# A change to a kernel

A Trainium2 kernel in Tile. Each change is traced through the code before it is run; then its result is given, and at the end why.

## The inputs

From the reference program:

~~~python
D_MODEL = 1024
BATCH = 1
SEQ = 1024
DEPTH = 1
N_META = 16
ATTN_WIDTH = D_MODEL // 2
SSM_WIDTH = D_MODEL - ATTN_WIDTH
N_ATTN_HEADS = 4
QK_DIM = ATTN_WIDTH // N_ATTN_HEADS // 2
V_DIM = 2 * QK_DIM
ROT_DIM = QK_DIM // 4
ROPE_THETA = 500000.0
SSM_GROUP = 16
N_SSM_GROUPS = SSM_WIDTH // SSM_GROUP
SSM_STATE = 64
D_FF = -(-8 * D_MODEL // (3 * 256)) * 256
Q_BLOCK = 128
EPS = 1e-6
QK_COLS = N_ATTN_HEADS * QK_DIM
V_COLS = N_ATTN_HEADS * V_DIM
IN_COLS = 4 * QK_COLS + V_COLS + SSM_WIDTH
kernel_name = "hybrid_diffattn_s5_parallel_heads"
_first_inputs = setup_inputs
_narrow_inputs = setup_inputs
~~~

The reference program's inputs, by name, type and shape:

~~~text
x: float32 [1, 1024, 1024]
meta: float32 [16, 1024]
pre_mix_g: float32 [1, 1024]
w_in: float32 [1, 1024, 2048]
lambda_q1: float32 [1, 64]
lambda_k1: float32 [1, 64]
lambda_q2: float32 [1, 64]
lambda_k2: float32 [1, 64]
subln_g: float32 [1, 128]
a_re: float32 [1, 32, 64]
a_im: float32 [1, 32, 64]
log_dt: float32 [1, 32]
b_re: float32 [1, 32, 64, 16]
b_im: float32 [1, 32, 64, 16]
c_re: float32 [1, 32, 16, 64]
c_im: float32 [1, 32, 16, 64]
d_skip: float32 [1, 512]
w_glu: float32 [1, 512, 512]
b_glu: float32 [1, 512]
ssm_out_g: float32 [1, 512]
w_out: float32 [1, 1024, 1024]
post_mix_g: float32 [1, 1024]
pre_ffn_g: float32 [1, 1024]
w_gate: float32 [1, 1024, 2816]
w_up: float32 [1, 1024, 2816]
w_down: float32 [1, 2816, 1024]
post_ffn_g: float32 [1, 1024]
~~~

## The kernel

This version passes the check below. Parts that the changes do not touch are left out, as marked.

~~~python
from contextlib import ExitStack
import numpy as np
import concourse.bass as bass
import concourse.tile as tile
from concourse import mybir
F32 = mybir.dt.float32
F32R = mybir.dt.float32r
BF16 = mybir.dt.bfloat16
AF = mybir.ActivationFunctionType
ALU = mybir.AluOpType
AX = mybir.AxisListType
PSUM = bass.MemoryType.PSUM
DRAM = bass.MemoryType.DRAM
P = 128
D = 1024
NX = 1024
NM = 16
L = NX + NM
KC = D // P
NB = NX // P
H = 4
# ... lines 22 to 28 left out
T = 8
NCH = L // T
WC = NCH - 1
class Plan:
# ... lines 33 to 38 left out
        self.clk = {k: 0.0 for k in ("pe", "act", "dve", "pool", "sp", "dma")}
# ... lines 40 to 54 left out
        lo = f0 + sum(s * (c - 1) for s, c in dims if s < 0)
        hi = f0 + sum(s * (c - 1) for s, c in dims if s > 0) + 1
# ... lines 57 to 90 left out
    def mark(self, x, kind, t, e=None):
# ... lines 92 to 111 left out
    def when(self, h):
        _, _, out, src = h
# ... lines 114 to 129 left out
    def tile(self, pool, shape, dtype, tag, name, bufs):
        ring = self.rings.setdefault((pool.name, tag), [])
        old = ring.pop(0) if len(ring) >= bufs else None
        if old is not None:
            self.flush([old])
        t = pool.tile(shape, dtype, tag=tag, name=name, bufs=bufs)
        k = self.tid(t)
        if old is not None:
            self.dead.add(old)
            self.floor[k] = max((m[2] + 0.2 for m in self.marks.pop(old, ())), default=0.0)
        ring.append(k)
        return t
# ... lines 142 to 149 left out
    def call(self, e, m, real, a, kw):
        if e == "sp":
            out, src = kw["out"], kw["in_"]
# ... lines 153 to 202 left out
        self.clk[e] = t + d
        self.last = d
# ... lines 205 to 243 left out
def N(*need):
    return need, "pe"
def W(fn):
    return fn, "pe"
DG = ((), "dve")
def G(eng, *need):
    return need, eng
def f(ap):
    return ap.bitcast(F32)
def build(tc, I, out, dbg=None):
    nc = tc.nc
    plan = Plan()
    plan.dram_in = {ap.tensor.name for ap in I.values()}
    pe, act, dve = Eng(plan, "pe", nc.tensor), Eng(plan, "act", nc.scalar), Eng(plan, "dve", nc.vector)
    pool, sp = Eng(plan, "pool", nc.gpsimd), Eng(plan, "sp", nc.sync)
    T_ = plan.tile
    def act_dma(out, src):
        plan.flush((plan.tid(out), plan.tid(src)))
        nc.scalar.dma_start(out=out, in_=src)
        plan.clk["act"] += 0.5
        plan.sent(out, src, plan.clk["act"])
    def dump(name, ap):
        if dbg is not None and name in dbg:
            plan.flush()
            dbg[name](ap)
    st = ExitStack()
    st.enter_context(tc.manual_schedule())
    cp = st.enter_context(tc.tile_pool(name="cp", bufs=1))
    dr = st.enter_context(tc.tile_pool(name="dr", bufs=1, space=DRAM))
# ... lines 273 to 277 left out
    flag = {}
# ... lines 279 to 284 left out
    def bank(tag, name):
        yield W(lambda: bank_free(tag))
        used = {k[0] for k in held}
        b = min((j for j in slots if j not in used), key=lambda j: plan.last_use(slots[j]))
        t = T_(ps, [P, 512], F32, b, name, 1)
        slots[b] = plan.tid(t)
        held[b, plan.tid(t)] = tag
        yield N(t)
        return t
    def free(t):
        k = [k for k in held if k[1] == plan.tid(t)]
        del held[k[0]]
    def open_pool(es, name, side="left"):
        p = es.enter_context(tc.tile_pool(name=name, bufs=1, side=side, reuse_waits="tile"))
        es.callback(plan.flush)
        return p
    u_d = dr.tile([L, 512], F32, name="u_d")
    v_d = dr.tile([L, 512], F32, name="v_d")
    qk_d = dr.tile([H, L, 256], F32, name="qk_d")
    h_d = dr.tile([NX, D], F32, name="h_d")
    y_d = dr.tile([NX, 512], F32, name="y_d")
    ident = cp.tile([P, P], F32, name="ident")
    identb = cp.tile([P, P], BF16, name="identb")
# ... lines 308 to 313 stand in the diff
    lamv = cp.tile([P, 2], F32, name="lamv")
    nlam = lamv[:, 1:2]
    pool.memset(mhalf, -0.5)
    pool.memset(ones, 1.0)
    pool.memset(lamv, 1.0)
    def rstd(ssq, inv_n, n=P, w=1, tag="ms"):
        ms = T_(sm, [P, 2], F32, tag, tag, 12)[:, :w]
# ... lines 321 to 327 left out
    def split(hi, lo, src, eng=None):
        act.copy(hi, src)
        (eng or dve).tensor_tensor(lo, src, f(hi), ALU.subtract)
    h_es, x_es, ao_es = ExitStack(), ExitStack(), ExitStack()
    s_es, sp_es, qs_es, us_es, gl_es = (ExitStack() for _ in range(5))
    ao = open_pool(ao_es, "ao")
    hp = open_pool(h_es, "hp")
    gp = open_pool(s_es, "gp", "right")
    ytok = gp.tile([P, T, 512], F32, name="ytok")
    pp = open_pool(sp_es, "pp", "right")
    xp = open_pool(x_es, "xp", "right")
    tp = open_pool(qs_es, "tp")
    gmix = xp.tile([P, D], F32, name="gmix")
    hT = {}
    w_in = I["w_in"][0].rearrange("(kc p) c -> p kc c", p=P)
    def load_x(b):
        xb = T_(xp, [P, D], F32, "x", f"x{b}", 5)
        sp.dma_start(out=xb, in_=I["x"][0, b * P:(b + 1) * P, :])
        return xb
    def norm(xb, n=P):
        junk = T_(xp, [P, D], F32, "jx", "junk", 2)
        ssq = col("ssq")
        act.activation(junk[:n], xb[:n], AF.Square, accum_out=ssq[:n])
        r = yield from rstd(ssq, 1.0 / D, n)
        yield G("dve", r)
        dve.scalar_tensor_tensor(xb[:n], xb[:n], r[:n], gmix[:n], ALU.mult, ALU.mult)
    def transpose_h(xb, b):
        hi = T_(hp, [P, KC, P], F32R, "hT", f"hTh{b}", 16)
        lo = T_(hp, [P, KC, P], F32R, "hT", f"hTl{b}", 16)
        for k4 in range(2):
            yield N(xb)
            t = yield from bank("t", "xT")
            for j in range(4):
                k = 4 * k4 + j
                pe.transpose(t[:, j * P:(j + 1) * P], xb[:, k * P:(k + 1) * P], ident)
            ks = slice(4 * k4, 4 * k4 + 4)
            split(hi[:, ks, :], lo[:, ks, :], t.rearrange("p (k c) -> p k c", k=4))
            free(t)
        hT[b] = hi, lo
# ... lines 367 to 378 left out
    x_t, xn, raws = {}, {}, []
# ... lines 380 to 389 left out
        sp.dma_start(out=x_t["m"][:NM], in_=I["meta"])
# ... lines 391 to 410 left out
        raw = T_(hp, [P, 2, 256], F32, "wraw", "wraw", 3)
# ... lines 412 to 470 left out
    def proj_stream():
        for gi, g in enumerate(groups):
            ws = []
# ... lines 474 to 502 left out
    def ev_stream():
        for n in range(len(groups) * 5):
# ... lines 505 to 530 left out
            if bp == 3:
                flag[g] = True
        h_es.close()
        flag["proj"] = True
    MAGIC = 12582912.0
    def exp_acc(dst, x, pl, pf):
        w = dst.shape[1:]
        def tmp(n, dt=F32):
            return pl.tile([P] + list(w), dt, tag=f"{pf}_{n}", name=f"{pf}_{n}")
# ... lines 540 to 543 left out
        dve.tensor_scalar(k, k, MAGIC, None, ALU.subtract)
# ... lines 545 to 560 left out
        dve.tensor_scalar(k1, k1, MAGIC, None, ALU.subtract)
        dve.tensor_tensor(k, k, k1, ALU.subtract)
# ... lines 563 to 569 left out
    def chunks(n):
# ... lines 571 to 574 left out
        for i in range(c):
            w = base if i < c - 1 else m - o
            r.append((o, w))
            o += w
        return r
    def prep_stream():
        yield W(lambda: 0 in hT)
        maskf = tp.tile([P, P], F32, name="maskf")
# ... lines 583 to 588 stand in the diff
        sp.dma_start(out=nat[:, 0, :], in_=I["a_re"][0].rearrange("(r g) p -> r (g p)", g=2))
        sp.dma_start(out=nat[:, 1, :], in_=I["a_im"][0].rearrange("(r g) p -> r (g p)", g=2))
        ldn = tp.tile([NPR, 2], F32, name="ldn")
        sp.dma_start(out=ldn, in_=I["log_dt"][0].rearrange("(r g) -> r g", g=2))
        ldb = tp.tile([NPR, 2, 64], F32, name="ldb")
        dve.tensor_copy(ldb, ldn[:, :, None].to_broadcast([NPR, 2, 64]))
        dn = tp.tile([NG, 16], F32, name="dn")
        sp.dma_start(out=dn, in_=I["d_skip"][0].rearrange("(g i) -> g i", i=16))
        bre = tp.tile([P, NPR, 16], F32, name="bre")
        bim = tp.tile([P, NPR, 16], F32, name="bim")
        sp.dma_start(out=bre, in_=I["b_re"][0].rearrange("(r g) p i -> (g p) r i", g=2))
        sp.dma_start(out=bim, in_=I["b_im"][0].rearrange("(r g) p i -> (g p) r i", g=2))
        cn = tp.tile([P, 4, 2, 2, 64], F32, name="cn")
        for ri, n in enumerate(("c_re", "c_im")):
            src = I[n][0].rearrange("(t g) h p -> (g h) t p", t=4)
            sp.dma_start(out=cn[:, :, 0, ri, :], in_=src)
            sp.dma_start(out=cn[:, :, 1, 1 - ri, :], in_=src)
        yield N(nat, ldb, dn)
        t = yield from bank("t", "parT")
        for j, src in enumerate((nat[:, 0, :], nat[:, 1, :], ldb.rearrange("r g p -> r (g p)"))):
            pe.transpose(t[:, j * NPR:(j + 1) * NPR], src, ident[:NPR, :NPR])
        pe.transpose(t[0:16, 64:64 + NG], dn, ident[:NG, :NG])
# ... lines 611 to 614 left out
        free(t)
        CY = [pp.tile([P, NG, 16], F32, name=f"CY{v}") for v in range(2)]
        yield N(cn)
        for v in range(2):
            t = yield from bank("t", "cT")
            for q in range(4):
                pe.transpose(t[:, q * P:(q + 1) * P], cn[:, q, v].rearrange("p a b -> p (a b)"), ident)
# ... lines 622 to 627 left out
            free(t)
        def small(name, pl=tp):
            return pl.tile(W16, F32, name=name)
# ... lines 631 to 684 left out
        def cmul(eng, dr_, di_, ar, ai, br, bi, shape, pl, tag, bufs=1):
# ... lines 686 to 729 left out
        for n in (1, 2, 4):
            lo = 2 if n == 1 else n + 1
            w = 1 if n == 1 else n
            src = slice(1, 1 + w)
# ... lines 734 to 776 left out
        S.update(up=up, r8=r8)
        def tables(hf, eng):
            qs = slice(8 * hf, 8 * hf + 8)
# ... lines 780 to 868 left out
    S, st1, stU, stX, tabs = {"y": 0, "w": 0, "u": 0}, {}, {}, {}, {}
    def tt(eng, o, a, b, op):
        eng.tensor_tensor(o, a, b, op)
    def ssm_u_stream():
# ... lines 873 to 875 left out
        def load(un):
            uq = T_(up, [P, T, 64], F32, "uq", "uq", 1)
            sp.dma_start(out=uq, in_=u_v[:, :, 64 * un:64 * un + 64])
            return uq
# ... lines 880 to 963 left out
    def ssm_stream():
# ... lines 965 to 985 left out
        for half in range(2):
            raw = T_(lp, [P, 2, 512], F32, "wgr", "wgr", 2)
            sp.dma_start(out=raw, in_=I["w_glu"][0].rearrange("(k p) c -> p k c", p=P)[:, 2 * half:2 * half + 2, :])
            wg.append((lp.tile([P, 2, 512], F32R, name=f"wgh{half}"), lp.tile([P, 2, 512], F32R, name=f"wgl{half}"), raw))
        sp.dma_start(out=bglu, in_=I["b_glu"][0].partition_broadcast(P))
        sp.dma_start(out=gsm, in_=I["ssm_out_g"][0].partition_broadcast(P))
        for hi, lo, raw in wg:
# ... lines 993 to 998 left out
    def glu_stream():
# ... lines 1000 to 1012 left out
        for t_ in range(T):
# ... lines 1014 to 1019 left out
            z = yield from bank("s", "z")
# ... lines 1021 to 1026 left out
            zq.append((t_, z))
    def gate_stream():
        for n in range(T):
            yield W(lambda: len(zq) > 0 and len(z2q) < 2)
            lp, wg, bglu, gsm = S["lp"]
# ... lines 1032 to 1036 left out
            free(z)
            yield G("act", zs)
            act.activation(zs, zs, AF.Tanh, scale=0.5)
            yield G("dve", zs)
            dve.scalar_tensor_tensor(y, zs, 1.0, y, ALU.add, ALU.mult)
            zq.pop(0)
            z2q.append((y, zs))
    def ynorm_stream():
        for n in range(T):
            yield W(lambda: len(z2q) > 0)
            lp, wg, bglu, gsm = S["lp"]
# ... lines 1048 to 1054 left out
            sp.dma_start(out=y_d.rearrange("(c t) h -> t c h", t=T)[n], in_=y)
            z2q.pop(0)
        dump("yn", ytok)
        gl_es.close()
        s_es.close()
        flag["ssm"] = True
    a_es = ExitStack()
    K, Q, V, E_, A, SC, KV = {}, {}, {}, {}, {}, {}, {}
    at = None
    def kv_stream():
        nonlocal at
# ... lines 1066 to 1106 stand in the diff
                q = T_(at, [P, 3, 512], F32R, "Q", "Q", 2)
                yield G("act", t)
                act.activation(q[0:64, 0, :], t[0:64], AF.Copy, scale=SCALE)
                act.activation(q[64:128, 1, :], t[64:128], AF.Copy, scale=SCALE)
                act.activation(q[64:128, 0, :], t[0:64], AF.Copy, scale=SCALE)
                act.activation(q[0:64, 1, :], t[64:128], AF.Copy, scale=SCALE)
                yield G("dve", q)
                dve.scalar_tensor_tensor(q[0:64, 2, :], t[0:64], SCALE, f(q[0:64, 0, :]), ALU.mult, ALU.subtract)
# ... lines 1115 to 1132 stand in the diff
        for _ in range(n):
            e_free.append(len(e_pool))
            e_pool[len(e_pool)] = pool_
    def e_done(t):
        e_free.append(e_of[plan.tid(t)])
    SP = {"n": 0, "p": 0, "e": 0, "o": 0}
# ... lines 1139 to 1145 stand in the diff
            yield from attn_scores(h, K[h], Q[h, i // 4], i)
            SP["n"] = n + 1
    def fin_stream():
        for h, i in todo:
            yield W(lambda: (h, i) in SC)
            yield from attn_fin(h, i)
    def attn_scores(h, K, Q, i):
        q = Q[:, :, (i % 4) * P:(i % 4) * P + P]
        n = NM + (i + 1) * P
        d0 = NM + i * P
        ch = chunks(n)
        nc_ = len(ch)
        nmx = T_(at, [P, 2, 3], F32, "nmx", "nmx", 5)[:, :, :nc_]
        ls = T_(at, [P, 2, 3], F32, "ls", "ls", 5)[:, :, :nc_]
        E = []
        for br in range(2):
            e = min(e_free, key=lambda j: plan.last_use(e_last.get(j)))
            e_free.remove(e)
            E.append(T_(e_pool[e], [P, L], F32, f"e{e}", f"E{br}", 1))
            e_of[plan.tid(E[br])] = e
            e_last[e] = plan.tid(E[br])
        for ci, (o, w0) in enumerate(ch):
            for br in range(2):
                Kb = K[br]
                half = slice(br * 64, br * 64 + 64)
                w = w0
                s = yield from bank("s", "s")
                yield N(Q, *K)
# ... lines 1174 to 1181 left out
                act.activation(E[br][:, o:o + w], s[:, :w], AF.Exp, bias=m, scale=1.0,
                               accum_out=ls[:, br, ci:ci + 1])
                free(s)
        SC[h, i] = E, nmx, ls, ch, n
    def attn_fin(h, i):
# ... lines 1187 to 1190 left out
        if nc_ > 1:
            nm = T_(at, [P, 2], F32, "nm", "nm", 5)
            yield G("dve", nmx)
            dve.tensor_reduce(nm, nmx, axis=AX.X, op=ALU.min)
            fac = T_(at, [P, 2, 3], F32, "fac", "fac", 5)[:, :, :nc_]
            yield G("pool", nm)
            tt(pool, fac, nm[:, :, None].to_broadcast(sh), nmx, ALU.subtract)
# ... lines 1198 to 1201 left out
            lsum = T_(at, [P, 2], F32, "lsum", "lsum", 5)
# ... lines 1203 to 1206 left out
            cf = T_(at, [P, 2, 3], F32, "cf", "cf", 5)[:, :, :nc_]
            tt(pool, cf, fac, lamv[:, :, None].to_broadcast(sh), ALU.mult)
        r = T_(at, [P, 2], F32, "rl", "rl", 5)
        yield G("dve", lsum)
        dve.reciprocal(r, lsum)
        co = T_(at, [P, 2, 3], F32, "co", "co", 5)[:, :, :nc_]
        yield G("pool", r)
        tt(pool, co, cf, r[:, :, None].to_broadcast(sh), ALU.mult)
        cf = co
        yield G("pool", cf)
        for ci, (o, w) in enumerate(ch):
            w = min(w, n - o)
            pool.tensor_scalar(E[0][:, o:o + w], E[0][:, o:o + w], cf[:, 0, ci:ci + 1], 0.0, ALU.mult, ALU.add)
        yield G("dve", E[0])
        for ci, (o, w) in enumerate(ch):
            w = min(w, n - o)
            dve.scalar_tensor_tensor(E[0][:, o:o + w], E[1][:, o:o + w], cf[:, 1, ci:ci + 1], E[0][:, o:o + w],
                                     ALU.mult, ALU.add)
# ... lines 1225 to 1232 stand in the diff
            i = 2 * p_
            yield W(lambda: (h, i + 1) in A and h in V)
            A2 = A[h, i], A[h, i + 1]
            v, vm = V[h]
            kbs = list(range(-1, i + 2))
            pv, pend = None, None
            def av(a_, ks):
                for jj, kb in enumerate(ks):
                    yield N(a_)
                    n_ = NM if kb < 0 else P
                    vh, vl = (vm[:, 0], vm[:, 1]) if kb < 0 else (v[:, 0, kb], v[:, 1, kb])
                    cs = slice(jj * 256, jj * 256 + 256)
# ... lines 1245 to 1247 left out
            for g0 in range(0, len(kbs), 2):
                ks = kbs[g0:g0 + 2]
                yield N(*A2)
                t = yield from bank("t", "aT")
                a_ = T_(at, [P, 2, 512], F32R, "A", "AT", 3)
                w = len(ks) * 256
                z0 = None
                for jj, kb in enumerate(ks):
                    c0 = 0 if kb < 0 else NM + kb * P
                    for bi in range(2):
# ... lines 1258 to 1261 left out
                        pe.transpose(t[:, o:o + P], A2[bi][:, c0:c0 + P], ident)
                yield G("act", t)
                for lo_, hi_ in ((0, w),) if z0 is None else ((0, z0), (z0 + P, w)):
                    if hi_ > lo_:
                        split(a_[:, 0, lo_:hi_], a_[:, 1, lo_:hi_], t[:, lo_:hi_])
                free(t)
                if z0 is not None:
                    pool.memset(f(a_[:, :, z0:z0 + P]), 0.0)
                if pend is not None:
                    if pv is None:
                        yield W(lambda: len(pvq) < 1)
                        yield N(pend[0])
                        pv = (yield from bank("v", "pv"))[:, 0:256]
                    yield N(pend[0])
                    yield from av(*pend)
                pend = a_, ks
            for a_ in (A.pop((h, i)), A.pop((h, i + 1))):
                e_done(a_)
            yield N(pend[0])
            yield from av(*pend)
            SP["p"] = n + 1
            pvq.append(pv)
    def ot_stream():
        for n, (h, p_) in enumerate(pairs):
            yield W(lambda: len(pvq) > 0 and ("w" in wp and len(oq) < 1 or SP["o"] < OQ))
            pv = pvq[0]
            direct = "w" in wp and len(oq) < 1
            sq = T_(ao, [P, 256], F32, "sq", "sq", 1)
            yield G("act", pv)
            if direct:
                oT = T_(ao, [P, 2, 256], F32R, "oT", "oT", 2)
                act.activation(oT[:, 0, :], pv, AF.Copy, scale=g08)
                act.activation(sq, pv, AF.Square)
                yield G("dve", oT)
                dve.scalar_tensor_tensor(oT[:, 1, :], pv, g08, f(oT[:, 0, :]), ALU.mult, ALU.subtract)
            else:
                oT = T_(at, [P, 256], F32, "ov", "ov", OQ)
                SP["o"] += 1
                act.activation(oT, pv, AF.Copy, scale=g08)
                act.activation(sq, pv, AF.Square)
            free(pvq.pop(0))
            yield N(sq)
            t = yield from bank("t", "ssq")
            for bi in range(2):
                pe.matmul(t[:, bi:bi + 1], lhsT=sq[:, bi * P:(bi + 1) * P], rhs=ones, start=True, stop=True)
            rs = yield from rstd(t[:, 0:2], 1.0 / P, P, 2, "rs")
# ... lines 1308 to 1328 stand in the diff
            raw = raws.pop(0)
            yield G("act", raw)
            pl, tag, nb = (wt, "wo", NWT) if k < 4 else (ws, "woy", 8)
            hi = T_(pl, [P, D], F32R, tag, "woh", nb)
            lo = T_(pl, [P, D], F32R, tag, "wol", nb)
            split(hi, lo, raw)
            wo[k] = hi, lo
        yield W(lambda: wp.get("y", 0) >= T)
        ws_es.close()
# ... lines 1338 to 1343 stand in the diff
            hi = T_(wt, [P, D], F32R, "wo", "woh", NWT)
# ... lines 1345 to 1365 stand in the diff
            yield G("act", t)
            split(mT[:, 0], mT[:, 1], t.rearrange("p (k c) -> p k c", k=4))
            free(t)
            for cc in range(2):
                yield W(lambda: 7 in wo)
                yield N(mT, *wo[7])
                cs = slice(cc * 512, cc * 512 + 512)
                t = yield from bank("m", "mix")
                for k in range(4):
                    yield N()
                    hi, lo = wo[4 + k]
                    pe.matmul(t, lhsT=mT[:, 0, k, :], rhs=hi[:, cs], start=(k == 0), stop=False)
                    pe.matmul(t, lhsT=mT[:, 0, k, :], rhs=lo[:, cs], start=False, stop=False)
                    pe.matmul(t, lhsT=mT[:, 1, k, :], rhs=hi[:, cs], start=False, stop=(k == 3))
# ... lines 1380 to 1382 left out
                else:
                    begun.add((t_, cc))
                    act.copy(part[t_][:, cs], t)
                free(t)
            wp["y"] = t_ + 1
    def omix_stream():
        for n, (h, p_) in enumerate(pairs):
            yield W(lambda: len(oq) > 0 and h in wo)
            h, p_, oT, rs, direct = oq[0]
            hi, lo = wo[h]
            if not direct:
                ov = oT
                oT = T_(ao, [P, 2, 256], F32R, "oT", "oT", 2)
                yield G("act", ov)
                split(oT[:, 0], oT[:, 1], ov)
                SP["o"] -= 1
            for bi in range(2):
                t_ = 2 * p_ + bi
                qs = slice(bi * P, bi * P + P)
                for cc in range(2):
                    yield N(oT, hi, lo)
                    cs = slice(cc * 512, cc * 512 + 512)
                    t = yield from bank("m", "mix")
                    pe.matmul(t, lhsT=oT[:, 0, qs], rhs=hi[:, cs], start=True, stop=False)
                    pe.matmul(t, lhsT=oT[:, 0, qs], rhs=lo[:, cs], start=False, stop=False)
                    pe.matmul(t, lhsT=oT[:, 1, qs], rhs=hi[:, cs], start=False, stop=True)
                    yield N()
                    if (t_, cc) in begun and "a2" in wp and max(plan.clk["act"], plan.clk["pool"] - 0.6) + DY < plan.clk["dve"]:
                        mx = T_(wp["a2"], [P, 512], F32, "mx", "mx", 2)
                        yield G("act", t, rs)
                        act.activation(mx, t, AF.Copy, scale=rs[:, bi:bi + 1])
                        yield G("pool", mx, part[t_])
                        pool.tensor_tensor(part[t_][:, cs], mx, part[t_][:, cs], ALU.add)
                    elif (t_, cc) in begun:
                        yield G("dve", t, rs, part[t_])
                        dve.scalar_tensor_tensor(part[t_][:, cs], t, rs[:, bi:bi + 1], part[t_][:, cs],
                                                 ALU.mult, ALU.add)
                    else:
                        begun.add((t_, cc))
                        act.activation(part[t_][:, cs], t, AF.Copy, scale=rs[:, bi:bi + 1])
                    free(t)
# ... lines 1424 to 1431 stand in the diff
    wgv = I["w_gate"][0].rearrange("(k p) f -> p k f", p=P)
    wuv = I["w_up"][0].rearrange("(k p) f -> p k f", p=P)
# ... lines 1434 to 1457 stand in the diff
                xr = T_(om, [P, D], F32, "xr", "xr", 4)
                b = ORD[n + len(xq)]
                sp.dma_start(out=xr, in_=I["x"][0, b * P:(b + 1) * P, :])
                xq.append(xr)
            yield W(lambda: t_ in odone and wp.get("y", 0) > t_ and len(hq) < 2)
            xr = xq.pop(0)
            pt = part[t_]
            ssq = col("ssq")
            yield G("act", pt)
            jk = T_(om, [P, D], BF16, "jk", "jk", 1)
            act.activation(jk, pt, AF.Square, accum_out=ssq)
            r = yield from rstd(ssq, 1.0 / D)
            yield G("dve", r)
            dve.scalar_tensor_tensor(pt, pt, r, gpm, ALU.mult, ALU.mult)
            eng = "pool" if plan.clk["pool"] + 1.2 < plan.clk["dve"] else "dve"
            yield G(eng, pt, xr)
# ... lines 1474 to 1490 stand in the diff
            yield G("act", xr)
            jk = T_(om, [P, D], BF16, "jk", "jk", 1)
# ... lines 1493 to 1522 stand in the diff
            for k4 in range(2):
                yield N(xr)
                t = yield from bank("t", "hT")
                for k in range(4):
# ... lines 1527 to 1534 stand in the diff
            for k in range(KC):
                ks = slice(k * P, k * P + P)
                pe.matmul(t, lhsT=wh[:, ks], rhs=H2[hf][0][:, k, :], start=(k == 0), stop=False)
                pe.matmul(t, lhsT=wh[:, ks], rhs=H2[hf][1][:, k, :], start=False, stop=False)
                pe.matmul(t, lhsT=wl[:, ks], rhs=H2[hf][0][:, k, :], start=False, stop=(k == KC - 1))
            return t
        def act_half(g, u, fh, fl, hf):
            cs = slice(hf * 512, hf * 512 + 512)
            sl = T_(fs, [P, 512], F32, "sl", "sl", 1)
            act.activation(sl, g, AF.Silu)
            dve.tensor_tensor(sl, sl, u, ALU.mult)
            free(g)
            free(u)
            act.copy(fh[:, cs], sl)
            dve.tensor_tensor(fl[:, cs], sl, f(fh[:, cs]), ALU.subtract)
        acc = part
        F1 = ORD[0] // 4
        def down_t(g, fbs, t_):
            tsl = slice(t_ * P, t_ * P + P)
            for cc in range(2):
                cs = slice(cc * 512, cc * 512 + 512)
                t = yield from bank("m", "dn")
                n = len(fbs)
                for i, (fh, fl, (wh, wl)) in enumerate(fbs):
# ... lines 1559 to 1561 left out
                if g == 0:
                    act.copy(acc[t_][:, cs], t)
                else:
                    dve.tensor_tensor(acc[t_][:, cs], t, acc[t_][:, cs], ALU.add)
                free(t)
        def finish(t_, hr, gpf):
            jk = T_(fw, [P, D], F32, "raw", "jkf", 3)
            ssq = col("ssq")
            act.activation(jk, acc[t_], AF.Square, accum_out=ssq)
            ms = T_(sm, [P, 2], F32, "ms", "ms", 12)[:, :1]
            dve.tensor_scalar(ms, ssq, 1.0 / D, EPS, ALU.mult, ALU.add)
            pool.tensor_tensor(ms, ms, mhalf[:, :1], ALU.pow)
            dve.scalar_tensor_tensor(acc[t_], acc[t_], ms, gpf, ALU.mult, ALU.mult)
# ... lines 1575 to 1610 stand in the diff
            yield N()
            u1 = yield from gu_half(wU, 1 - F1)
            act_half(g1, u1, fh, fl, 1 - F1)
            if fb + 1 < NF:
                nU = split_f(ru, "u", eng)
                rd = load_f(I["w_down"][0, fsl(fb + 1), :])
                wG, wU = nG, nU
            fbs.append((fh, fl, wD))
            if fb % 2 == 0 and prev is not None:
                for t_ in range(T):
                    yield N()
                    yield from down_t(fb // 2 - 1, prev, t_)
            if fb % 2 == 1:
                prev, fbs = fbs, []
        gpf = T_(fw, [P, D], F32, "fd", "gpf", 6)
        sp.dma_start(out=gpf, in_=I["post_ffn_g"][0].partition_broadcast(P))
        for t_ in range(T):
            hr = T_(fw, [P, D], F32, "raw", "hrl", 3)
            sp.dma_start(out=hr, in_=h_d[t_ * P:(t_ + 1) * P, :])
            yield from down_t(NF // 2 - 1, prev, t_)
# ... lines 1631 to 1637 stand in the diff
    ])
    for es in (fp_es, f_es, ao_es, wt_es, pt_es):
        es.close()
    st.close()
def consts():
    inv = np.float32(500000.0) ** (-np.arange(0, 16, 2, dtype=np.float32) / np.float32(16))
    pos = np.arange(L, dtype=np.float32)
# ... lines 1645 to 1648 left out
    rc = np.zeros((P, NB + 1, 16), np.float32)
    rs = np.zeros((P, NB + 1, 16), np.float32)
    for b in range(NB):
        rc[:, b] = cc[NM + b * P:NM + (b + 1) * P]
        rs[:, b] = ss[NM + b * P:NM + (b + 1) * P]
    rc[:NM, NB] = cc[:NM]
    rs[:NM, NB] = ss[:NM]
    i = np.arange(P)
    mask = np.where(i[None, :] <= i[:, None], 0.0, -3e38).astype(np.float32)
    return {"ident": np.eye(P, dtype=np.float32), "rope_c": rc, "rope_s": rs, "mask": mask}
_INS = ["x", "meta", "pre_mix_g", "w_in", "lambda_q1", "lambda_k1", "lambda_q2", "lambda_k2", "subln_g",
        "a_re", "a_im", "log_dt", "b_re", "b_im", "c_re", "c_im", "d_skip", "w_glu", "b_glu", "ssm_out_g",
        "w_out", "post_mix_g", "pre_ffn_g", "w_gate", "w_up", "w_down", "post_ffn_g"]
def kernel(**inputs):
# ... lines 1663 to 1666 left out
    for name, a in [(n, np.ascontiguousarray(inputs[n])) for n in _INS] + list(consts().items()):
        arrays[f"in_{name}"] = a
        aps[name] = nc.dram_tensor(f"in_{name}", a.shape, mybir.dt.from_np(a.dtype), kind="ExternalInput").ap()
    out = nc.dram_tensor("out_0", (1, NX, D), F32, kind="ExternalOutput").ap()
# ... lines 1671 to 1674 left out
~~~

## The check

Each version is built for the chip and then run in the instruction-level simulator with its race detector on. The run must end, and the outputs must be finite and agree with the reference within bounds. A version can fail by a data race, a semaphore race, a deadlock, NaN or inf, wrong values, a read of memory that it has not written, or a refusal by the build. The simulator fills memory that was never written with NaN and refuses most reads of bytes that still belong to an earlier tile. Tile gives a tile its slot at its first write; tiles of one tag take their slots in the order in which the code first writes them, while other ready work may be reordered; a deadlock over slots is found when the kernel is built.

## Change 1, to the kernel above

~~~diff
--- before.py
+++ after.py
@@ -308,6 +308,7 @@
     maskb = cp.tile([P, P], BF16, name="maskb")
     rope_c = cp.tile([P, NB + 1, 16], F32, name="rope_c")
     rope_s = cp.tile([P, NB + 1, 16], F32, name="rope_s")
+    gffT = cp.tile([P, KC], F32, name="gffT")
     g08 = cp.tile([P, 1], F32, name="g08")
     ones = cp.tile([P, 1], F32, name="ones")
     mhalf = cp.tile([P, 2], F32, name="mhalf")
@@ -583,6 +584,7 @@
         sp.dma_start(out=maskf, in_=I["mask"])
         sp.dma_start(out=rope_c, in_=I["rope_c"])
         sp.dma_start(out=rope_s, in_=I["rope_s"])
+        sp.dma_start(out=gffT, in_=I["pre_ffn_g"][0].rearrange("(k p) -> p k", p=P))
         sp.dma_start(out=g08, in_=I["subln_g"][0].rearrange("(p o) -> p o", o=1))
         W16 = [P, NPR]
         nat = tp.tile([NPR, 2, P], F32, name="nat")
@@ -1066,41 +1068,61 @@
         yield W(lambda: "proj" in flag)
         at = open_pool(a_es, "at")
         e_add(at, NE1)
-        def load_qk(h, hf):
-            raw = T_(at, [P, 4, 256], F32, "raw", "rawqk", NRAW)
+        def load(job):
+            kind, h, hf = job[:3]
+            raw = T_(at, [P, 4, 256], F32, "raw", "raw", NRAW)
+            if kind == "v":
+                vmr = T_(at, [NM, P], F32, "vmr", "vmr", 1)
+                sp.dma_start(out=vmr, in_=v_d[0:NM, h * P:(h + 1) * P])
+                raw = raw.rearrange("p a (b c) -> p (a b) c", b=2)
+                sp.dma_start(out=raw, in_=v_d[NM:, h * P:(h + 1) * P].rearrange("(b p) c -> p b c", p=P))
+                return raw, vmr
+            rm = None
+            if hf == 0 and "k" in kind:
+                rm = T_(at, [NM, 256], F32, "rm", "rm", 1)
+                sp.dma_start(out=rm, in_=qk_d[h, 0:NM, :])
             r0 = NM + hf * 512
             sp.dma_start(out=raw, in_=qk_d[h, r0:r0 + 512, :].rearrange("(b p) c -> p b c", p=P))
-            return raw
+            return raw, rm
+        def kevac(h, t, cols):
+            KA, KB = K[h]
+            yield G("act", t)
+            act.copy(KA[0:64, cols], t[0:64])
+            act.copy(KB[64:128, cols], t[64:128])
+            yield G("dve", KA, KB)
+            dve.tensor_tensor(KA[64:128, cols], t[0:64], f(KA[0:64, cols]), ALU.subtract)
+            dve.tensor_tensor(KB[0:64, cols], t[64:128], f(KB[64:128, cols]), ALU.subtract)
+            free(t)
+        def last(seq, ok):
+            return max((n + 1 for n, x in enumerate(seq) if ok(x)), default=0)
+        jobs = []
         for h in range(H):
-            yield W(lambda: ("qk", h) in flag and ("v", h // 2) in flag)
-            rm = T_(at, [NM, 256], F32, "rm", "rm", 1)
-            sp.dma_start(out=rm, in_=qk_d[h, 0:NM, :])
-            raw = load_qk(h, 0)
-            K[h] = [T_(at, [P, L], F32R, "K", f"K{j}", 4) for j in range(2)]
-            KA, KB = K[h]
-            def kevac(t, cols):
-                yield G("act", t)
-                act.copy(KA[0:64, cols], t[0:64])
-                act.copy(KB[64:128, cols], t[64:128])
-                yield G("dve", KA, KB)
-                dve.tensor_tensor(KA[64:128, cols], t[0:64], f(KA[0:64, cols]), ALU.subtract)
-                dve.tensor_tensor(KB[0:64, cols], t[64:128], f(KB[64:128, cols]), ALU.subtract)
-            yield N(rm)
-            t = yield from bank("t", "kmT")
-            pe.transpose(t[:, :NM], rm[:, 128:256], ident[:NM, :NM])
-            yield from kevac(t[:, :NM], slice(0, NM))
-            free(t)
-            for hf in range(2):
-                if hf:
-                    raw = load_qk(h, 1)
+            jobs += [("kq" if h < 2 else "k", h, 0), ("kq", h, 1), ("v", h, 0)]
+        jobs += [("q", 2, 0), ("q", 3, 0)]
+        qs = [j[1:] for j in jobs if "q" in j[0]]
+        pend = []
+        for n, job in enumerate(jobs):
+            while len(pend) < NRAW and n + len(pend) < len(jobs):
+                pend.append(load(jobs[n + len(pend)]))
+            raw, rm = pend.pop(0)
+            kind, h, hf = job
+            if "k" in kind:
+                if hf == 0:
+                    yield W(lambda: SP["n"] >= last(todo, lambda x: x[0] == h - 2))
+                    K[h] = [T_(at, [P, L], F32R, "K", f"K{j}", 4) for j in range(2)]
+                    yield N(rm)
+                    t = yield from bank("t", "kmT")
+                    pe.transpose(t[:, :NM], rm[:, 128:256], ident[:NM, :NM])
+                    yield from kevac(h, t[:, :NM], slice(0, NM))
                 yield N(raw)
                 t = yield from bank("t", "kT")
                 for b in range(4):
                     pe.transpose(t[:, b * P:(b + 1) * P], raw[:, b, 128:256], ident)
-                yield from kevac(t, slice(NM + hf * 512, NM + hf * 512 + 512))
-                free(t)
-                yield W(lambda: SP["n"] >= (h - 1) * NB + 4 * hf + 4)
-                yield N()
+                yield from kevac(h, t, slice(NM + hf * 512, NM + hf * 512 + 512))
+            if "q" in kind:
+                m = qs.index((h, hf))
+                yield W(lambda: m < 2 or SP["n"] >= last(todo, lambda x: (x[0], x[1] // 4) == qs[m - 2]))
+                yield N(raw)
                 t = yield from bank("t", "qT")
                 for b in range(4):
                     pe.transpose(t[:, b * P:(b + 1) * P], raw[:, b, 0:128], ident)
@@ -1115,18 +1137,16 @@
                 dve.scalar_tensor_tensor(q[64:128, 2, :], t[64:128], SCALE, f(q[64:128, 1, :]), ALU.mult, ALU.subtract)
                 free(t)
                 Q[h, hf] = q
-            yield W(lambda: SP["p"] >= (h - 1) * 4)
-            vm = T_(at, [NM, 2, P], F32R, "VM", "VM", 2)
-            vmr = T_(at, [NM, P], F32, "vmr", "vmr", 1)
-            sp.dma_start(out=vmr, in_=v_d[0:NM, h * P:(h + 1) * P])
-            v = T_(at, [P, 2, NB, P], F32R, "VV", "VV", 2)
-            vr = T_(at, [P, 4, 256], F32, "raw", "vraw", NRAW).rearrange("p a (b c) -> p (a b) c", b=2)
-            sp.dma_start(out=vr, in_=v_d[NM:, h * P:(h + 1) * P].rearrange("(b p) c -> p b c", p=P))
-            yield G("act", vmr)
-            split(vm[:, 0], vm[:, 1], vmr, pool)
-            yield G("act", vr)
-            split(v[:, 0], v[:, 1], vr, pool)
-            V[h] = v, vm
+            if kind == "v":
+                yield W(lambda: SP["p"] >= last(pairs, lambda x: x[0] == h - 2))
+                vm = T_(at, [NM, 2, P], F32R, "VM", "VM", 2)
+                v = T_(at, [P, 2, NB, P], F32R, "VV", "VV", 2)
+                yield G("act", rm)
+                split(vm[:, 0], vm[:, 1], rm, pool)
+                yield G("act", raw)
+                split(v[:, 0], v[:, 1], raw, pool)
+                V[h] = v, vm
+        flag["kv"] = True
     e_free, e_pool, e_of, e_last = [], {}, {}, {}
     NE1, NE2, NSC = 5, 3, 4
     def e_add(pool_, n):
@@ -1139,7 +1159,9 @@
     OQ = 1
     NRAW = 2
     DY = 0.3
-    todo = [(h, i) for h in range(H) for i in (range(NB) if h < H - 1 else (6, 7, 4, 5, 2, 3, 0, 1))]
+    pairs = [(h, p_) for h in (0, 1) for p_ in range(NB // 2)]
+    pairs += [(h, p_) for p_ in range(NB // 2 - 1, -1, -1) for h in (2, 3)]
+    todo = [(h, i) for h, p_ in pairs for i in (2 * p_, 2 * p_ + 1)]
     def score_stream():
         for n, (h, i) in enumerate(todo):
             yield W(lambda: (h, i // 4) in Q and len(SC) < NSC and len(e_free) >= 2)
@@ -1225,8 +1247,7 @@
         del SC[h, i]
         e_done(E[1])
         A[h, i] = E[0]
-    pairs = [(h, p_) for h in range(H) for p_ in (range(NB // 2) if h < H - 1 else range(NB // 2 - 1, -1, -1))]
-    ORD = [t_ for h, p_ in pairs[-(NB // 2):] for t_ in (2 * p_, 2 * p_ + 1)]
+    ORD = [t_ for h, p_ in pairs if h == H - 1 for t_ in (2 * p_, 2 * p_ + 1)]
     pvq, oq = [], []
     def pv_stream():
         for n, (h, p_) in enumerate(pairs):
@@ -1308,21 +1329,20 @@
             free(t)
             oq.append((h, p_, oT, rs, direct))
     pt_es, wt_es, ws_es, a2_es, u_es = (ExitStack() for _ in range(5))
-    NWT = 6
+    NWT, NWR, NXO, NMT = 6, 1, 1, 1
     part, wo, wp, begun = [], {}, {}, set()
     def wo_stream():
         yield W(lambda: "ssm" in flag)
         pt = open_pool(pt_es, "part", "right")
         part.extend(pt.tile([P, D], F32, name=f"part{t_}") for t_ in range(T))
         wt = wp["w"] = open_pool(wt_es, "wt", "right")
-        yield W(lambda: "proj" in flag)
         ws = open_pool(ws_es, "ws", "right")
         wp["s"] = ws
         order = [4, 5, 6, 7, 0]
         raws = []
         for n, k in enumerate(order):
-            while len(raws) < min(2, len(order) - n):
-                raw = T_(ws, [P, D], F32, "wor", "wor", 2)
+            while len(raws) < min(NWR, len(order) - n):
+                raw = T_(ws, [P, D], F32, "wor", "wor", NWR)
                 kk = order[n + len(raws)]
                 sp.dma_start(out=raw, in_=I["w_out"][0, kk * P:(kk + 1) * P, :])
                 raws.append(raw)
@@ -1338,6 +1358,7 @@
         a2 = wp["a2"] = open_pool(a2_es, "a2", "right")
         e_add(a2, NE2)
         for k in (1, 2, 3):
+            yield W(lambda: k < 3 or wp.get("op", 0) >= NB // 2)
             raw = T_(a2, [P, D], F32, "wor", "wor", 1)
             sp.dma_start(out=raw, in_=I["w_out"][0, k * P:(k + 1) * P, :])
             yield G("act", raw)
@@ -1345,21 +1366,20 @@
             lo = T_(wt, [P, D], F32R, "wo", "wol", NWT)
             split(hi, lo, raw, pool)
             wo[k] = hi, lo
-            yield W(lambda: wp.get("oh", 0) >= k)
         flag["wo"] = True
     def y_stream():
         yield W(lambda: "s" in wp and "ssm" in flag)
         xq = []
         mTq = []
         for t_ in range(T):
-            while len(xq) < min(2, T - t_):
-                xo = T_(wp["s"], [P, 512], F32, "xo", "xo", 2)
+            while len(xq) < min(NXO, T - t_):
+                xo = T_(wp["s"], [P, 512], F32, "xo", "xo", NXO)
                 b = t_ + len(xq)
                 sp.dma_start(out=xo, in_=y_d[b * P:(b + 1) * P, :])
                 xq.append(xo)
             xo = xq.pop(0)
             yield N(xo)
-            mT = T_(wp["s"], [P, 2, 4, P], F32R, "mT", "mT", 2)
+            mT = T_(wp["s"], [P, 2, 4, P], F32R, "mT", "mT", NMT)
             t = yield from bank("t", "mT")
             for k in range(4):
                 pe.transpose(t[:, k * P:(k + 1) * P], xo[:, k * P:(k + 1) * P], ident)
@@ -1424,8 +1444,7 @@
                 if h == H - 1:
                     odone.add(t_)
             oq.pop(0)
-            if n % (NB // 2) == NB // 2 - 1:
-                wp["oh"] = h + 1
+            wp["op"] = n + 1
         flag["attn"] = True
         del wp["a2"]
     f_es, om_es, fp_es, f2_es = (ExitStack() for _ in range(4))
@@ -1434,24 +1453,13 @@
     def fsl(fb):
         return slice(fb * P, fb * P + P)
     def chain_stream():
-        yield W(lambda: "wo" in flag and wp.get("oh", 0) >= H - 1 and H - 1 in V)
+        yield W(lambda: "wo" in flag and "kv" in flag)
         om = open_pool(om_es, "om", "right")
         gpm = om.tile([P, D], F32, name="gpm")
-        gff = om.tile([P, D], F32, name="gff")
         sp.dma_start(out=gpm, in_=I["post_mix_g"][0].partition_broadcast(P))
-        sp.dma_start(out=gff, in_=I["pre_ffn_g"][0].partition_broadcast(P))
-        first = {}
-        def first_load(n, src):
-            raw = T_(at, [P, 4, 256], F32, "raw", "fraw", NRAW)
-            first[n] = raw.rearrange("p a b -> p (a b)")
-            sp.dma_start(out=raw.rearrange("p a (k f) -> p (a k) f", k=2), in_=src)
-        def first_split(n):
-            hi = T_(wp["w"], [P, D], F32R, "wo", n + "h", NWT)
-            lo = T_(wp["w"], [P, D], F32R, "wo", n + "l", NWT)
-            split(hi, lo, first[n], pool)
-            wp[n] = hi, lo
-        first_load("wG", wgv[:, :, fsl(0)])
-        S["om"] = om, gff
+        raw = T_(at, [P, 4, 256], F32, "raw", "fraw", NRAW)
+        sp.dma_start(out=raw.rearrange("p a (k f) -> p (a k) f", k=2), in_=wgv[:, :, fsl(0)])
+        S["om"] = om, raw.rearrange("p a b -> p (a b)")
         xq = []
         for n, t_ in enumerate(ORD):
             while len(xq) < min(2, T - n) and (len(xq) < 1 or len(hq) < 2):
@@ -1474,17 +1482,20 @@
             (pool if eng == "pool" else dve).tensor_tensor(xr, pt, xr, ALU.add)
             hq.append((t_, xr))
             if n == 1:
-                yield G("act", first["wG"])
-                first_split("wG")
-                first_load("wU", wuv[:, :, fsl(0)])
-            if n == 3:
-                yield G("act", first["wU"])
-                first_split("wU")
+                yield G("pool", S["om"][1])
+                wp["wG"] = first_split(S["om"][1], wp["w"], "wo", NWT, "wG", pool)
+    def first_split(raw, pl, tag, nb, n, eng):
+        rv = raw.rearrange("p (k c) -> p k c", k=KC)
+        eng.tensor_tensor(rv, rv, gffT[:, :, None].to_broadcast([P, KC, P]), ALU.mult)
+        hi = T_(pl, [P, D], F32R, tag, n + "h", nb)
+        lo = T_(pl, [P, D], F32R, tag, n + "l", nb)
+        split(hi, lo, raw, eng)
+        return hi, lo
     hq, odone, hdone = [], set(), set()
     def chain2_stream():
         for n in range(T):
             yield W(lambda: len(hq) > 0)
-            om, gff = S["om"]
+            om = S["om"][0]
             t_, xr = hq[0]
             ssq = col("ssq")
             pt = part[t_]
@@ -1493,30 +1504,20 @@
             act.activation(jk, xr, AF.Square, accum_out=ssq)
             act_dma(h_d[t_ * P:(t_ + 1) * P, :], xr)
             r = yield from rstd(ssq, 1.0 / D)
-            yield G("dve", r)
-            dve.scalar_tensor_tensor(pt, xr, r, gff, ALU.mult, ALU.mult)
+            if plan.clk["act"] + 0.4 < plan.clk["dve"]:
+                yield G("act", r)
+                act.activation(pt, xr, AF.Copy, scale=r)
+            else:
+                yield G("dve", r)
+                dve.tensor_scalar(pt, xr, r, 0.0, ALU.mult, ALU.add)
             hdone.add(t_)
             hq.pop(0)
         om_es.close()
         flag["om"] = True
-    def ffn_stream():
-        yield W(lambda: SP["p"] == len(pairs) and SP["o"] == 0 and len(pvq) == 0 and "wG" in wp and "wU" in wp)
-        a_es.close()
-        h2p = open_pool(f_es, "h2p")
-        H2 = [[h2p.tile([P, KC, 512], F32R, name=f"H2{hf}{p_}") for p_ in range(2)] for hf in range(2)]
-        fw = fs = None
-        def load_f(src):
-            raw = T_(fw, [P, D], F32, "raw", "raw", 3)
-            sp.dma_start(out=raw.rearrange("p (k f) -> p k f", k=KC) if len(src.shape) == 3 else raw, in_=src)
-            return raw
-        def split_f(raw, name, eng):
-            pl, tag, n = {"d": (fw, "fd", 6), "g": (wp["w"], "wo", NWT), "u": (ft, "fu", 4)}[name]
-            hi = T_(pl, [P, D], F32R, tag, name + "h", n)
-            lo = T_(pl, [P, D], F32R, tag, name + "l", n)
-            act.copy(hi, raw)
-            eng.tensor_tensor(lo, raw, f(hi), ALU.subtract)
-            return hi, lo
-        def hn_T(t_):
+    def ht_stream():
+        yield W(lambda: "H2" in wp)
+        H2 = wp["H2"]
+        for n, t_ in enumerate(ORD):
             yield W(lambda: t_ in hdone)
             xr = part[t_]
             hf, tl = t_ // 4, t_ % 4
@@ -1527,8 +1528,33 @@
                     kk = 4 * k4 + k
                     pe.transpose(t[:, k * P:(k + 1) * P], xr[:, kk * P:(kk + 1) * P], ident)
                 ks, tsl = slice(4 * k4, 4 * k4 + 4), slice(tl * P, tl * P + P)
+                yield G("act", t)
                 split(H2[hf][0][:, ks, tsl], H2[hf][1][:, ks, tsl], t.rearrange("p (k c) -> p k c", k=4))
                 free(t)
+            wp["hT"] = n + 1
+    def ffn_stream():
+        yield W(lambda: SP["p"] == len(pairs) and SP["o"] == 0 and len(pvq) == 0 and "wG" in wp)
+        a_es.close()
+        h2p = open_pool(f_es, "h2p")
+        H2 = [[h2p.tile([P, KC, 512], F32R, name=f"H2{hf}{p_}") for p_ in range(2)] for hf in range(2)]
+        wp["H2"] = H2
+        fw = open_pool(f_es, "fw")
+        fs = open_pool(f_es, "fs")
+        ft = None
+        def load_f(src):
+            raw = T_(fw, [P, D], F32, "raw", "raw", 3)
+            sp.dma_start(out=raw.rearrange("p (k f) -> p k f", k=KC) if len(src.shape) == 3 else raw, in_=src)
+            return raw
+        def split_f(raw, name, eng):
+            if name != "d":
+                rv = raw.rearrange("p (k c) -> p k c", k=KC)
+                dve.tensor_tensor(rv, rv, gffT[:, :, None].to_broadcast([P, KC, P]), ALU.mult)
+            pl, tag, n = {"d": (fw, "fd", 6), "g": (wp["w"], "wo", NWT), "u": (ft, "fu", 4)}[name]
+            hi = T_(pl, [P, D], F32R, tag, name + "h", n)
+            lo = T_(pl, [P, D], F32R, tag, name + "l", n)
+            act.copy(hi, raw)
+            eng.tensor_tensor(lo, raw, f(hi), ALU.subtract)
+            return hi, lo
         def gu_half(w, hf):
             wh, wl = w
             t = yield from bank("s", "gu")
@@ -1575,36 +1601,34 @@
             pool.tensor_tensor(acc[t_], acc[t_], hr, ALU.add)
             sp.dma_start(out=out[0, t_ * P:(t_ + 1) * P, :], in_=acc[t_])
         wG = wp["wG"]
-        for t_ in ORD[:4]:
-            yield from hn_T(t_)
-        wU = wp["wU"]
+        ru = load_f(wuv[:, :, fsl(0)])
+        rd = load_f(I["w_down"][0, fsl(0), :])
+        yield G("pool", ru)
+        wU = first_split(ru, fw, "fd", 6, "wU", pool)
         fbs, prev = [], None
-        ft = None
         for fb in range(NF):
             eng = dve if fb < 1 else pool
-            yield N(*wG)
+            if fb == 0:
+                yield W(lambda: wp.get("hT", 0) >= 4)
+            yield N(*wG, *H2[F1])
             g0 = yield from gu_half(wG, F1)
+            yield N(*wU)
+            u0 = yield from gu_half(wU, F1)
             if fb == 0:
-                for t_ in ORD[4:]:
-                    yield from hn_T(t_)
+                yield W(lambda: wp.get("hT", 0) >= T)
+                g1 = yield from gu_half(wG, 1 - F1)
                 yield W(lambda: "om" in flag and "attn" in flag)
                 a2_es.close()
-                dump("h", h_d)
-                dump("u", u_d)
-                fw = open_pool(f_es, "fw")
-                fs = open_pool(f_es, "fs")
                 ft = open_pool(fp_es, "ft", "right")
-                rd = load_f(I["w_down"][0, fsl(0), :])
-            yield N(*wU)
-            u0 = yield from gu_half(wU, F1)
             fh = T_(ft, [P, D], F32R, "fT", "fh", 6)
             fl = T_(ft, [P, D], F32R, "fT", "fl", 6)
             wD = split_f(rd, "d", eng)
             act_half(g0, u0, fh, fl, F1)
             if fb + 1 < NF:
                 rg = load_f(wgv[:, :, fsl(fb + 1)])
-            yield N()
-            g1 = yield from gu_half(wG, 1 - F1)
+            if fb > 0:
+                yield N()
+                g1 = yield from gu_half(wG, 1 - F1)
             if fb + 1 < NF:
                 ru = load_f(wuv[:, :, fsl(fb + 1)])
                 nG = split_f(rg, "g", eng)
@@ -1631,7 +1655,7 @@
             finish(t_, hr, gpf)
     start()
     plan.run([
-        fin_stream(), score_stream(), ot_stream(), pv_stream(), omix_stream(), chain_stream(), chain2_stream(), kv_stream(),
+        fin_stream(), score_stream(), ot_stream(), pv_stream(), omix_stream(), chain_stream(), chain2_stream(), ht_stream(), kv_stream(),
         ynorm_stream(), gate_stream(), glu_stream(), ssm_z_stream(), ssm_stream(), ssm_u_stream(),
         ev_stream(), x_stream(), norm_stream(), weight_stream(), prep_stream(), table_stream(), proj_stream(),
         wo_stream(), y_stream(), ffn_stream(),
~~~

### Trace

1. The diff, in order.
   - A new `gffT` [128, 8] goes in `cp`, and a DMA fills it in `prep_stream`.
   - `kv_stream` becomes a list of 14 jobs with a prefetch of depth `NRAW` = 2, on tags `raw`, `rm`, `vmr`, `K`, `Q`, `VM`, `VV`.
   - `pairs` and `todo` are reordered so that heads 2 and 3 interleave; `ORD` is filtered.
   - `wo_stream` and `y_stream` get smaller rings, the inner "proj" wait goes, and `k == 3` waits on `wp["op"]`.
   - `chain_stream` loses `gff` and splits only wG. The gain moves into the weights through `first_split` and `split_f`.
   - `chain2_stream` scales by `r` only. `ht_stream` is new. `ffn_stream` opens `fw` and `fs` early, and for fb 0 computes g1 early.

2. `gffT` and the gain. The DMA view is `"(k p) -> p k"`, so gffT[p,k] = g[128k+p]. `wgv` is `"(k p) f -> p k f"`, and the raw weights carry row 128k+p in block k. `rv = raw.rearrange("p (k c) -> p k c", k=KC)` with `gffT[:, :, None].to_broadcast([P, KC, P])` multiplies exactly that row. fb 0's wG and wU go through `first_split`; later g and u go through `split_f` with `name != "d"`; w_down is skipped. Each weight is scaled once, and `chain2_stream` no longer multiplies by the gain. The write of `gffT` comes in `prep_stream`, long before `ssm`, and Tile carries the dependency. The values agree.

3. Prefetch in `kv_stream`. n=0: jobs 0 and 1 are loaded and 0 is popped. n=1: job 2 is loaded into job 0's slot, whose transposes are already emitted. n=2: job 3 is loaded into job 1's slot, along with `rm` of head 1, while `rm` of head 0 was read at n=0. `vmr` of job 5 is loaded at n=4, after its use at n=2. n=13: nothing is left to load. Does a third live `raw` ever appear? No; two is the most.

4. Rings Q and K against the score order. `qs` = (0,0),(0,1),(1,0),(1,1),(2,1),(3,1),(2,0),(3,0). `todo`: head 0 is 0–7, head 1 is 8–15, then (2,6),(2,7),(3,6),(3,7),(2,4),(2,5),(3,4),(3,5),(2,2) and so on.
   - m=2 waits for n≥4, m=3 for 8, m=4 for 12, m=5 for 16, m=6 for 22, m=7 for 24.
   - Score 16 needs Q[2,1] (job 7, wait 12), and score 18 needs Q[3,1] (job 10, wait 16).
   - Score 24 needs Q[2,0] (job 12, wait 22).
   - K[2] waits for 8 and K[3] for 16.
   - V[2] waits for p≥4 and V[3] for p≥8, whose pairs need only V[0] and V[1].

   No wait depends on a later job. K is complete before Q[2,1] and Q[3,1] are published, because the "k" branch precedes the "q" branch.

5. The `wo` ring, `NWT` = 6, so three pairs. wo[0], wo[1], wo[2] fill it; wo[3] reuses wo[0] behind `op >= 4`, after all head-0 pairs. wG reuses wo[1]; `first_split` runs at n==1, after `odone` holds tiles 6 and 7, that is after pair index 9, past head 1. nG reuses wo[2] behind `"attn" in flag`. No cycle of slots arises. With heads 2 and 3 alternating, omix needs both wo[2] and wo[3]; neither waits on head 2 or 3.

6. Part completeness. `odone.add(t_)` happens at h=3, and in every p_ head 2 comes directly before head 3, so all four heads are added by then. `ORD` = 6,7,4,5,2,3,0,1, F1 = 1, and `hT >= 4` means tiles 4–7, which fill `H2[1]`. The other half waits for `hT >= T`. `acc` reuses `part` only after that wait. This closes.

7. `fd` ring, six: wU, wD0, wD1; wD2 takes wU's slots (used only at fb 0); wD3 takes wD0's after fb 2's `down_t`. `gpf` takes one of wD19's. `raw`: ru, rd, rg, then ru's slot again. This is in order.

8. PSUM. For fb 0, g0, u0 and g1 are held together on tag "s", where the earlier code held two. Does tag "s" allow three? `bank_free` is in lines left out. Scores are finished by then (`SP["p"] == len(pairs)`), "t" serves `ht_stream` and "m" serves omix, so no printed line shows a conflict. The Trainium skill gives eight banks per partition; g0, u0 and g1 take three, leaving five for the other tags.

9. Pool stacks. Right side: part, wt, ws (closed), a2, om; om closes in `chain2_stream` before `a2_es.close()`, and then ft opens. Left side: ao, at (closed), h2p, fw, fs. `a_es.close()` waits for "wG" in `wp`, so `fraw` has been read in program order. The order is right.

10. Space when `fw` opens, now beside om and a2.
    - Left: ao 5120, h2p 65536, fw 12288+24576, fs 2048; sum 109568.
    - Right: part 32768, wt 24576, a2 4096+12480+4096 (`mx` only if used), om 4096+16384+2048; sum 100544.
    - cp is about 2336.

    The total is 212448 plus `sm`, whose size stands in lines left out. The Trainium skill's SBUF page leaves about 208 KiB, 212992 bytes. The margin is about 544 bytes with `mx` and about 4.6 KiB without it, so the sum does not settle it. `sl` and `ft` are first written after a2 is gone: the steady state then is 210208 plus `sm`, against 210176 plus `sm` in the passing code. A refusal is possible but not shown.

11. The removed "proj" wait lets `ws` open while `hp` lives. `ws` shrinks from 52 to 42 KiB by `NWR`, `NXO` and `NMT`; part of `hp` is left out. y_stream with rings of one: `xo` and `mT` of t_ are fully read in program order before t_+1 writes them, so only time is lost.

12. Operand legality. Pool touches only SBUF (`raw`, `gffT`, `hi`, `lo`), in keeping with the skill's rule that GpSimd has no PSUM access. `act.activation(pt, xr, AF.Copy, scale=r)` takes a [128,1] scale, as ScalarE allows. The added multiplications are fp32 in place with equal shapes.

13. Weighing. Data flow, rings and waits all close. The riskiest access is wG's write over wo[1], closed by the wait on `odone`. What remains is the space at `fw`'s opening and the third "s" bank, both resting on lines left out. The forecast is a pass, with a build refusal for space as the main alternative.

Verdict before the run: it passes the check (chance of passing: 66 in 100).

### Result

The version was refused by the build.

~~~text
ValueError: Not enough space for pool "fs" with 2 kb per partition, max_allocated=0 in MemoryType.SB. There was 0.4375 kb per partition left
  Pool allocated at kernel.py:298
  line 1696, in kernel: build(tc, aps, out)
  line 1665, in build: st.close()
~~~

## Trying a fix

Step 10 of the trace looked at this place but did not settle it: pool "fs" asks for 2 kb where 0.4375 kb is left beside `a2` and `om`. Its only tile, `sl`, is first needed after `a2_es.close()`, so the early `fs = open_pool(f_es, "fs")` is the line to move there.

~~~diff
--- before.py
+++ after.py
@@ -1540,6 +1540,5 @@
         wp["H2"] = H2
         fw = open_pool(f_es, "fw")
-        fs = open_pool(f_es, "fs")
-        ft = None
+        fs = ft = None
         def load_f(src):
             raw = T_(fw, [P, D], F32, "raw", "raw", 3)
@@ -1620,4 +1619,5 @@
                 yield W(lambda: "om" in flag and "attn" in flag)
                 a2_es.close()
+                fs = open_pool(f_es, "fs")
                 ft = open_pool(fp_es, "ft", "right")
             fh = T_(ft, [P, D], F32R, "fT", "fh", 6)
~~~

With `fs` opened later, `fw` fits as the message shows. Closing `a2` (20672 bytes with `mx`) and `om` (22528) frees 43200; `ft` takes 40960 and `fs` 2048, so 448 becomes 640 bytes. The left stack keeps its order. The message came from `st.close()`, so `plan.run` had finished and the three "s" banks were granted. A race or slot deadlock hidden by the refusal remains the main risk; a pass is likelier. Chance of passing: 80 in 100.

The patched version passed the check.

The run confirms that everything now fits and that the check finds no other fault; the patched version was not run on a chip. The patch cures the fault for the check. It gives up only the early opening of `fs`, whose tile `sl` is written later anyway, and `fw` stays early. The run does not print the 640 bytes, which assume that `mx` counts in `a2`. Cutting the `mx` ring to one tile is another place, untested.

## Why change 1 failed

The build's space check decides: pools open together share one partition's bytes, and a pool counts from where it is opened, not from its first write. The SBUF page of the Trainium skill gives the budget of step 10. Before the change, `fw` and `fs` were opened only behind "om" in `flag` and `a2_es.close()`, so neither stood beside `om` and `a2`.

On a chip. The build refuses this version, so no program exists and nothing reaches a chip.

The trace in hindsight. Step 10 found the right place and added the right terms, 212448 with `mx`, but closed with "the sum does not settle it", and step 13 ranked the overflow below a pass.

Two checks were omitted. `sm` was treated as wholly unknown, although `T_(sm, [P, 2], F32, tag, tag, 12)` and the tags "ms" and "rs" give two rings of twelve tiles; padded to 32 bytes these are 768, above step 10's margin of about 544 bytes. Step 10's own `cp` figure had already used that padding.

The case without `mx` was left as an even alternative. The `mx` branch in `omix_stream` is printed and writes into `wp["a2"]`; only the modelled clocks decide whether it is taken, so this part was likely rather than certain before the run. Afterwards the message settles it: without `mx`, `sm` would be about 6,100 bytes, while the earlier kernel's steady state of 210176 allows at most about 2,650. "About 4.6 KiB" is 4640 bytes by step 10's figures, nearer 4.5.

The "s" bank question of step 8 was no fault: the patched version also holds `g0`, `u0` and `g1` together.

To carry over. When a change opens a pool earlier, add up in bytes every pool still open at that line, small padded rings and conditionally used tags included. If every tag counted is really used, a margin smaller than the printed parts of an uncounted pool taken together means the build will refuse it.
